# A change to a kernel

A Trainium2 kernel in Tile. Each change is traced through the code before it is run; then its result is given, and at the end why.

## The inputs

From the reference program:

~~~python
D_MODEL = 1024
BATCH = 1
SEQ = 2048
DEPTH = 1
DEC_BATCH = 8
DEC_SEQ = 1
PAST_LEN = 2048
PAGE_SIZE = 128
D_A = 512
HD_A = 64
H_A = D_A // HD_A
KV_A = 2
G_A = H_A // KV_A
WINDOW = 128
N_BUCKETS = 32
MAX_DIST = 128
D_B = 512
H_B = 8
DH_B = D_B // H_B
CHUNK_B = 128
D_C = 512
H_C = 4
DK_TOT = D_C // 2
DK_C = DK_TOT // H_C
DV_C = D_C // H_C
GLA_RANK = 16
GLA_TAU = 16.0
GLA_CHUNK = 64
D_MIX = D_A + D_B + D_C
EPS = 1e-6
NEG = -1e30
SPLITS = [D_A, KV_A * HD_A, KV_A * HD_A, D_A,
          D_B, D_B, D_B,
          DK_TOT, DK_TOT, D_C, D_C, GLA_RANK]
D_IN = sum(SPLITS)
kernel_name = "hymba_swa_gmlp_gla_step"
_first_inputs = setup_inputs
_narrow_inputs = setup_inputs
~~~

The reference program's inputs, by name, type and shape:

~~~text
x_prompt: float32 [1, 2048, 1024]
x_sample: float32 [8, 1, 1024]
state_swa_k: float32 [1, 8, 128, 2, 64]
state_swa_v: float32 [1, 8, 128, 2, 64]
state_gla: float32 [1, 8, 4, 64, 128]
rel_bias: float32 [32, 8]
norm_g: float32 [1, 1024]
w_in: float32 [1, 1024, 4368]
sinks: float32 [1, 8]
spatial_w: float32 [1, 8, 128, 128]
spatial_b: float32 [1, 8, 128]
chunk_ln_g: float32 [1, 512]
chunk_ln_b: float32 [1, 512]
gla_w_up: float32 [1, 16, 256]
gla_b_up: float32 [1, 256]
gla_norm_g: float32 [1, 512]
w_out: float32 [1, 1536, 1024]
final_norm_g: float32 [1024]
~~~

## The kernel

This version passes the check below. Parts that the changes do not touch are left out, as marked.

~~~python
import math
from contextlib import ExitStack
import concourse.bass as bass
import concourse.tile as tile
from concourse import mybir
from concourse._compat import with_exitstack
from concourse.masks import make_identity
F32 = mybir.dt.float32
F16 = mybir.dt.float16
BF16 = mybir.dt.bfloat16
I32 = mybir.dt.int32
U32 = mybir.dt.uint32
AF = mybir.ActivationFunctionType
ALU = mybir.AluOpType
AX = mybir.AxisListType
PSUM = bass.MemoryType.PSUM
DRAM = bass.MemoryType.DRAM
SEQ = 2048
NB = 8
DM = 1024
DMIX = 1536
EPS = 1e-6
NCH = 8
CT = SEQ // NCH
NTILE = SEQ // 128
# ... lines 26 to 36 left out
def hybrid_step_kernel(ctx: ExitStack, tc: tile.TileContext, I, O):
    nc = tc.nc
    V, S, G, PE, SP = nc.vector, nc.scalar, nc.gpsimd, nc.tensor, nc.sync
    cst = ctx.enter_context(tc.tile_pool(name="cst", bufs=1))
    sm = ctx.enter_context(tc.tile_pool(name="sm", bufs=4))
    hp_ = ctx.enter_context(tc.tile_pool(name="hT", bufs=8))
    sl_ = ctx.enter_context(tc.tile_pool(name="slot", bufs=4))
    one = ctx.enter_context(tc.tile_pool(name="one", bufs=1))
    wk = ctx.enter_context(tc.tile_pool(name="wk", bufs=2))
    psp = ctx.enter_context(tc.tile_pool(name="psp", bufs=3, space=PSUM))
    psm = ctx.enter_context(tc.tile_pool(name="psm", bufs=5, space=PSUM))
    dr = ctx.enter_context(tc.tile_pool(name="dr", bufs=1, space=DRAM))
    cnt = [0]
    ONE = ("sinkc", "selc", "sw0", "sla", "slx", "sqd", "ski", "spr")
    WB = {"ph": 1, "yy": 6}
    def nm(s):
        cnt[0] += 1
        return f"{s}_{cnt[0]}"
    def small(shape, dt=F32, tag=None):
        w = 1
        for d in shape[1:]:
            w *= d
        return sm.tile(shape, dt, tag=tag or f"sm{w}", name=nm("sm"), bufs=1 if tag in ONE else 8 if w <= 16 else 4)
    def pbank():
        return psp.tile([128, 512], F32, tag="pp", name=nm("pp"))
    def mbank():
        return psm.tile([128, 512], F32, tag="mx", name=nm("mx"))
    def hbuf(shape, dt):
        return hp_.tile(shape, dt, tag="hT", name=nm("hb"))
    def slot(shape, dt):
        return sl_.tile(shape, dt, tag="slot", name=nm("sl"))
    def w4(tag, shape, dt=F32):
        return wk.tile(shape, dt, tag=tag, name=nm(tag), bufs=WB.get(tag, 2))
    y_d = dr.tile([SEQ + NB, DMIX], F32, name="y_d")
    e_d = dr.tile([8, ETAB], F32, name="e_d")
    hs_d = dr.tile([16, DM], F16, name="hs_d")
    ys_d = dr.tile([16, DMIX], F16, name="ys_d")
    sp_d = dr.tile([NB, DIN], F32, name="sp_d")
    w_in = I["w_in"][0]
    w_out = I["w_out"][0]
    xp = I["x_prompt"][0]
    xs = I["x_sample"].rearrange("b t d -> (b t) d")
    ident = cst.tile([128, 128], F32, name="ident")
    ones = cst.tile([128, 128], F32, name="ones")
    upm = cst.tile([128, 128], F32, name="upm")
    gcol = cst.tile([128, 8], F32, name="gcol")
    gmax2 = cst.tile([128, 1], F32, name="gmax2")
    sinkb = cst.tile([128, 8], F32, name="sinkb")
    hs = cst.tile([128, 8, 16], F16, name="hs")
    LR = cst.tile([128, NTILE, 16], F32, name="LR")
    invs = cst.tile([128, 16], F32, name="invs")
# ... lines 88 to 124 stand in the diff
    INVI = {}
    def prep_slice(name, idx, cols, stage, dst, junk):
        n = sum(w for _, w in cols)
        inv = invs[:, idx:idx + 1]
        INVI[name] = inv
        st = {}
        def load():
            sg = stage()
            st["sg"] = sg
            c = 0
            for off, w in cols:
                for i, (ap, k0, k1) in enumerate(sg):
                    SP.dma_start(out=ap[:, :, c:c + w],
                                 in_=w_in[k0 * 128:k1 * 128, off:off + w].rearrange("(k p) n -> p k n", p=128))
                c += w
        def sq():
            st["dst"] = dst()
            SL[name] = st["dst"]
            acc = small([128, len(st["sg"])])
            for i, (ap, k0, k1) in enumerate(st["sg"]):
                jk = st["dst"][:, 0, k0:k1, :].bitcast(BF16)
                S.activation(out=jk, in_=ap, func=AF.Square, accum_out=acc[:, i:i + 1])
# ... lines 147 to 156 stand in the diff
        def split(a, b):
            def f():
                for ap, k0, k1 in st["sg"]:
                    for k in range(max(a, k0), min(b, k1)):
                        src = ap[:, k - k0, :]
                        hi = st["dst"][:, 0, k, :]
                        lo = st["dst"][:, 1, k, :]
                        gk = st["gs"][:, k:k + 1]
                        S.activation(out=hi, in_=src, func=AF.Copy, scale=gk)
                        V.scalar_tensor_tensor(out=lo, in0=src, scalar=gk, in1=hi, op0=ALU.mult, op1=ALU.subtract)
            return f
        return [load, sq, split(0, 4), split(4, 8)]
    def stage_h(n):
        def f():
            return [(hbuf([128, 4, n], F32), 0, 4), (hbuf([128, 4, n], F32), 4, 8)]
        return f
    def stage_slot(n):
        def f():
            return [(slot([128, 8, n], F32), 0, 8)]
        return f
    def dst_slot(n):
        return lambda: slot([128, 2, 8, n], F16)
    def dst_one(n):
        return lambda: one.tile([128, 2, 8, n], F16, tag="s1", name=nm("s1"))
    hT = {}
    xst = {}
    def h_alloc(c):
        hT[c] = hbuf([128, 2, 8, CT], F16)
    def x_bufs(j):
        if "buf" not in xst:
            xst["buf"] = slot([128, 4096], F32)
        b = xst["buf"][:, j * 2048:(j + 1) * 2048]
        return b[:, 0:DM], b[:, DM:2 * DM].bitcast(F16).rearrange("p (a b) -> p a b", a=2)
    def x_load(t):
# ... lines 191 to 202 stand in the diff
    def h_tile(t):
        c, j = divmod(t, 2)
        if j == 0:
            h_alloc(c)
        xt, xh = x_bufs(j)
        norm_split(xt, xh, 128)
        for hl in range(2):
            SP.dma_start_transpose(out=hT[c][:, hl, :, j * 128:(j + 1) * 128], in_=xh[:, hl, :])
    def hs_prep():
        xt, xh = x_bufs(0)
        xt, xh = xt[:NB], xh[:NB]
        SP.dma_start(out=xt, in_=xs)
        norm_split(xt, xh, NB)
        for hl in range(2):
            SP.dma_start(out=hs_d[hl * 8:(hl + 1) * 8, :], in_=xh[:, hl, :])
        SP.dma_start_transpose(out=hs, in_=hs_d)
    PASSES = ((0, 0), (0, 1), (1, 0))
    def mm_col(name, c0, m, c):
        ps = pbank()
        w, h = SL[name], hT[c]
        n = 0
        for k in range(8):
            for wl, hl in PASSES:
                PE.matmul(ps[:m, :CT], w[:, wl, k, c0:c0 + m], h[:, hl, k, :], start=(n == 0), stop=(n == 23))
                n += 1
        return ps
    def mm_tok(name, c0, n_, c, j):
        ps = pbank()
# ... lines 231 to 241 left out
    def sample_proj(name, n, outs, keep=None):
        w = SL[name]
        nt = (n + 127) // 128
        ps = mbank()
        for ct in range(nt):
# ... lines 247 to 253 left out
        col = keep if keep is not None else sm.tile([128, 4, 8], F32, tag="scol", name=nm("scol"), bufs=2)
        tmp = sm.tile([128, 4, 8], F32, tag="stmp", name=nm("stmp"), bufs=2)
        pv = ps.rearrange("p (a b) -> p a b", b=16)
        inv = INVI[name]
        S.activation(out=tmp[:, :nf, :], in_=pv[:, :nf, 8:16], func=AF.Copy, scale=inv)
        V.scalar_tensor_tensor(out=col[:, :nf, :], in0=pv[:, :nf, 0:8], scalar=inv, in1=tmp[:, :nf, :],
                               op0=ALU.mult, op1=ALU.add)
        if n % 128:
            m = n % 128
            S.activation(out=tmp[:m, nf, :], in_=pv[:m, nf, 8:16], func=AF.Copy, scale=inv[:m])
            V.scalar_tensor_tensor(out=slr, in0=pv[:m, nf, 0:8], scalar=inv[:m], in1=tmp[:m, nf, :],
                                   op0=ALU.mult, op1=ALU.add)
# ... lines 266 to 273 left out
    def startup_consts():
# ... lines 275 to 278 left out
        V.tensor_reduce(out=gm, in_=gcol, axis=AX.X, op=ALU.max, apply_absolute_value=True)
        ps = mbank()
        PE.matmul(ps[:1, 0:128], gm, ident, start=True, stop=True)
        m1 = small([1, 1])
        V.tensor_reduce(out=m1, in_=ps[:1, 0:128], axis=AX.X, op=ALU.max)
# ... lines 284 to 286 left out
        V.tensor_copy(out=g1, in_=ps2[:, 0:1])
        V.tensor_tensor(out=gmax2, in0=g1, in1=g1, op=ALU.mult)
    def late_consts():
# ... lines 290 to 293 left out
        relx = sm.tile([33, 8], F32, tag="relx", name="relx", bufs=1)
# ... lines 295 to 298 left out
        ps = mbank()
        PE.matmul(ps[:8, :ETAB], relx, oh, start=True, stop=True)
        et = w4("yy", [8, ETAB])
        V.tensor_copy(out=et, in_=ps[:8, :ETAB])
# ... lines 303 to 323 left out
        V.tensor_scalar(out=cS, in0=INVI["A0"], scalar1=INVI["A1"], scalar2=0.125 / (QS * QS), op0=ALU.mult, op1=ALU.mult)
        V.tensor_scalar(out=hgA, in0=INVI["A2"], scalar1=0.5, scalar2=None, op0=ALU.mult)
        V.tensor_scalar(out=cA, in0=hgA, scalar1=INVI["A1"], scalar2=1.0 / QS, op0=ALU.mult, op1=ALU.mult)
# ... lines 327 to 352 left out
    def unit_va(c, j):
        def f():
            t = 2 * c + j
            ps = mm_tok("A1", 128, 144, c, j)
            vt = sm.tile([128, 2, 2, 64], F16, tag="vt", name=nm("vt"), bufs=5)
# ... lines 358 to 363 left out
            if t == NTILE - 1:
# ... lines 365 to 382 left out
    def unit_gate(name, hg, c, j):
        def f():
# ... lines 385 to 388 left out
            V.scalar_tensor_tensor(out=g, in0=g, scalar=1.0, in1=ps, op0=ALU.add, op1=ALU.mult)
        return f
    ast = {}
    def a_scores(n, hb):
        def f():
            c, j = divmod(n, 2)
            W = 256 if n else 128
# ... lines 396 to 398 left out
            for pr in range(2):
# ... lines 400 to 407 left out
                V.scalar_tensor_tensor(out=L[:, 2 * pr:2 * pr + 2, :], in0=pv, scalar=cS,
                                       in1=BM["t"][:, h0:h0 + 2, 256 - W:256], op0=ALU.mult, op1=ALU.add)
        return f
    def a_soft(n, hb):
        def f():
# ... lines 413 to 415 left out
            V.tensor_reduce(out=mx, in_=L, axis=AX.X, op=ALU.max)
# ... lines 417 to 419 left out
            V.tensor_scalar(out=nb, in0=m2, scalar1=-1.0, scalar2=PBIAS, op0=ALU.mult, op1=ALU.add)
            sd = small([128, 4])
            V.tensor_tensor(out=sd, in0=sk, in1=nb, op=ALU.add)
            den = small([128, 4])
            for i in range(4):
                S.activation(out=L[:, i, :], in_=L[:, i, :], func=AF.Exp, bias=nb[:, i:i + 1],
                             accum_out=den[:, i:i + 1])
# ... lines 427 to 431 left out
    def a_split(n, hb):
        def f():
            st = ast[n, hb]
            L = st["L"]
            W = 256 if n else 128
# ... lines 437 to 440 left out
            V.tensor_tensor(out=den2, in0=st["den"], in1=st["es"], op=ALU.add)
            if hb == 0:
                rc = sm.tile([128, 8], F32, tag="rc", name=nm("rc"), bufs=3)
# ... lines 444 to 448 left out
            nt = 4 * (W // 128)
            PT = w4("pt", [128, 2, nt, 128], F16)
# ... lines 451 to 484 left out
    def consts_B():
# ... lines 486 to 489 left out
        wsT["bs"] = sm.tile([128, 8], F32, tag="bs", name="bs", bufs=1)
# ... lines 491 to 495 left out
        SP.dma_start(out=bsr, in_=I["spatial_b"][0])
        for q in range(2):
            ps = mbank()
            for i in range(4):
                PE.transpose(ps[:, i * 128:(i + 1) * 128], ws[:, 4 * q + i, :], ident)
            V.tensor_tensor(out=wsT["w"][:, 4 * q:4 * q + 4, :], in0=ps.rearrange("p (a b) -> p a b", a=4),
                            in1=upm.unsqueeze(1).to_broadcast([128, 4, 128]), op=ALU.mult)
        ps = mbank()
        PE.transpose(ps[:, 0:8], bsr, ident[:8, :8])
        V.tensor_copy(out=wsT["bs"], in_=ps[:, 0:8])
    vf = {}
    def unit_vb(c, j):
        def f():
            ps = mm_tok("B0", 0, 512, c, j)
            if j == 0:
                vf[c] = w4("kk", [128, 2, 512])
            S.activation(out=vf[c][:, j, :], in_=ps, func=AF.Copy, scale=INVI["B0"])
        return f
    def unit_ub(c, j):
        def f():
            ps = mm_tok("B2", 0, 512, c, j)
            g = Gt[2 * c + j]
            V.tensor_tensor(out=g, in0=ps, in1=g, op=ALU.mult)
        return f
    def ln_stats(src, p, nt):
        mv = small([p, nt, 2])
        for j in range(nt):
# ... lines 523 to 532 stand in the diff
        def f():
            r, nmr = ln_stats(vf[c], 128, 2)
            for j in range(2):
                S.activation(out=vf[c][:, j, :], in_=vf[c][:, j, :], func=AF.Identity, scale=r[:, j:j + 1],
                             bias=nmr[:, j:j + 1])
        return f
    def b_aff(c):
        def f():
            for j in range(2):
                V.tensor_tensor(out=vf[c][:, j, :], in0=vf[c][:, j, :], in1=wsT["g"], op=ALU.mult)
                V.tensor_tensor(out=vf[c][:, j, :], in0=vf[c][:, j, :], in1=wsT["b"], op=ALU.add)
        return f
    yB = {}
    def b_mix(c, hb):
        def f():
            if hb == 0:
                yB[c] = w4("Lp", [128, 2, 512])
            ps = mbank()
            pv = ps.rearrange("p (a b) -> p a b", a=4)
            for i in range(4):
                h = 4 * hb + i
                PE.matmul(pv[:, i, :], wsT["w"][:, h, :], vf[c][:, :, h * 64:(h + 1) * 64], start=True, stop=True)
            t = w4("yy", [128, 4, 128])
            V.tensor_tensor(out=t, in0=pv, in1=wsT["bs"][:, 4 * hb:4 * hb + 4].unsqueeze(2).to_broadcast([128, 4, 128]),
                            op=ALU.add)
            for j in range(2):
                cs = slice(hb * 256, hb * 256 + 256)
# ... lines 560 to 572 left out
    def c0_up(g):
        def f():
# ... lines 575 to 581 left out
            for hp in range(2):
                ps = mbank()
                PE.matmul(ps, wup[:, hp * 128:(hp + 1) * 128], lrT, start=True, stop=True)
                V.tensor_scalar(out=bh[g][:, hp, :], in0=ps, scalar1=bup[:, hp:hp + 1], scalar2=None, op0=ALU.add)
# ... lines 586 to 596 left out
    def c0_scan(g):
        def f():
            V.scalar_tensor_tensor(out=c0[g], in0=bh[g], scalar=0.0, in1=c0[g], op0=ALU.min, op1=ALU.subtract)
            for hp in range(2):
                for i in range(4):
                    bs_ = slice(i * 128, i * 128 + 128)
                    V.tensor_tensor_scan(out=bh[g][:, hp, bs_], data0=ones, data1=c0[g][:, hp, bs_], initial=0.0,
                                         op0=ALU.mult, op1=ALU.add)
# ... lines 605 to 618 left out
    def consts_C():
# ... lines 620 to 624 left out
        V.tensor_tensor(out=Fs, in0=Bl, in1=Bm, op=ALU.subtract)
        V.tensor_tensor(out=Fs[:, :, 0:15], in0=Fs[:, :, 0:15], in1=Bm[:, :, 1:16], op=ALU.add)
        S.activation(out=Fs, in_=Fs, func=AF.Exp, scale=1.0 / 16.0)
        V.tensor_scalar(out=cq, in0=INVI["C0"], scalar1=0.125, scalar2=None, op0=ALU.mult)
# ... lines 629 to 683 left out
    def c_out(c, j):
        def f():
# ... lines 686 to 697 left out
                    if n:
                        PE.matmul(pv[:, hp, :], QKc[c][rows, 0, hp, sl], gl["Sh"][rows, hp, :], start=False, stop=True)
            ps = mbank()
            pd = ps[:, 0:256].rearrange("p (a b) -> p a b", a=2)
            for par in range(2):
                rows = slice(par * 64, par * 64 + 64)
                for hp in range(2):
                    h = 2 * hp + par
                    PE.matmul(pd[rows, hp, :], gl["kT"][j][:, h * 64:(h + 1) * 64], v[:, h * 128:(h + 1) * 128],
                              start=True, stop=True)
            fb = Fs[:, :, n:n + 1].to_broadcast([128, 2, 128])
            if n:
                V.tensor_tensor(out=gl["Z"], in0=pd, in1=gl["Sh"], op=ALU.add)
                V.tensor_tensor(out=gl["Sh"], in0=gl["Z"], in1=fb, op=ALU.mult)
            else:
                V.tensor_tensor(out=gl["Sh"], in0=pd, in1=fb, op=ALU.mult)
            if n == NTILE - 1:
                for par in range(2):
                    SP.dma_start(out=O["gla_state_prompt"][0, 0].rearrange("(a b) d v -> b d a v", b=2)[par],
                                 in_=gl["Sh"][par * 64:par * 64 + 64])
        return f
    def c_norm(c, j):
        def f():
            n = 2 * c + j
            y0, y1 = w4("yy", [128, 512]), w4("yy", [128, 512])
            sq = y0.rearrange("p (a b) -> p a b", a=4)
# ... lines 724 to 734 stand in the diff
            V.scalar_tensor_tensor(out=y0, in0=y1, scalar=hgC, in1=Gt[n],
                                   op0=ALU.mult, op1=ALU.mult)
            SP.dma_start(out=y_d[n * 128:(n + 1) * 128, 1024:1536], in_=y0)
        return f
    def mixC(c):
        return [[c_kT(c)], [c_att(c, 0)], [c_out(c, 0)], [c_norm(c, 0), c_att(c, 1)], [c_out(c, 1)], [c_norm(c, 1)]]
    wo = {}
    wos = cst.tile([128, 2], F32, name="wos")
    fin = {}
    def wo_sum(i):
        def f():
            st = slot([128, 4, DM], F32)
            SP.dma_start(out=st, in_=w_out[i * 512:(i + 1) * 512, :].rearrange("(k p) n -> p k n", p=128))
            if i == 0:
                fin["acc"] = sm.tile([128, 3], F32, tag="woacc", name="woacc", bufs=1)
            S.activation(out=st, in_=st, func=AF.Square, accum_out=fin["acc"][:, i:i + 1])
# ... lines 751 to 761 stand in the diff
            st = slot([128, 4, DM], F32)
            fin["st", i] = st
            SP.dma_start(out=st, in_=w_out[i * 512:(i + 1) * 512, :].rearrange("(k p) n -> p k n", p=128))
        return f
    def wo_split(i, q):
        def f():
            st = fin["st", i]
            w = hbuf([128, 2, 2, DM], F16)
            wo[2 * i + q] = w
            src = st[:, 2 * q:2 * q + 2, :]
            S.activation(out=w[:, 0], in_=src, func=AF.Copy, scale=wos[:, 0:1])
            V.scalar_tensor_tensor(out=w[:, 1], in0=src, scalar=wos[:, 0:1], in1=w[:, 0], op0=ALU.mult, op1=ALU.subtract)
        return f
    def fin_consts():
        fin["g"] = w4("Lp", [128, DM])
        SP.dma_start(out=fin["g"], in_=I["final_norm_g"].partition_broadcast(128))
    FT = {}
    def f_load(t):
        def f():
            F = slot([128, 4096], F32)
            FT[t] = {"y": F[:, 0:1536], "x": F[:, 1536:2560],
                     "h": F[:, 2560:4096].bitcast(F16).rearrange("p (a b) -> p a b", a=2)}
            SP.dma_start(out=FT[t]["y"], in_=y_d[t * 128:(t + 1) * 128, :])
# ... lines 785 to 796 stand in the diff
                               op0=ALU.mult, op1=ALU.subtract)
    def f_prep(t):
        def f():
            d = FT[t]
            d["inv"] = sm.tile([128, 1], F32, tag="finv", name=nm("finv"), bufs=4)
            y_split(d, 128, d["inv"])
            yT = hbuf([128, 2, 12, 128], F16)
            d["yT"] = yT
            for hl in range(2):
# ... lines 806 to 816 stand in the diff
        def f():
            d = FT[t]
            ps = pbank()
            n = 0
            cs = slice(half * 512, half * 512 + 512)
            for k in range(12):
                for hl, wl in PASSES:
                    PE.matmul(ps, d["yT"][:, hl, k, :], wo[k // 2][:, wl, k % 2, cs], start=(n == 0), stop=(n == 35))
                    n += 1
            V.scalar_tensor_tensor(out=d["x"][:, cs], in0=ps, scalar=d["inv"], in1=d["x"][:, cs],
                                   op0=ALU.mult, op1=ALU.add)
            if half == 1:
                final_norm(d["x"], O["y_prompt"][0, t * 128:(t + 1) * 128, :], d["y"][:, 0:1024], 128)
                FT.pop(t)
        return f
    sa = {}
    def sA_load():
        kp, vp = w4("pt", [128, 8, 128]), w4("pt", [128, 8, 128])
        sa["K"], sa["V"] = kp, vp
        for t, nm_, off in ((kp, "state_swa_k", OFF["ka"]), (vp, "state_swa_v", OFF["va"])):
            SP.dma_start(out=t[1:128], in_=I[nm_][0, :, 1:128].rearrange("t s k d -> s t (k d)"))
            SP.dma_start(out=t[0:1], in_=sp_d[:, off:off + 128].unsqueeze(0))
        for nm_, o_, off in (("state_swa_k", "swa_k_sample", OFF["ka"]), ("state_swa_v", "swa_v_sample", OFF["va"])):
            SP.dma_start(out=O[o_][0, :, 0:127].rearrange("t s k d -> t (s k d)"),
                         in_=I[nm_][0, :, 1:128].rearrange("t s k d -> t (s k d)"))
            SP.dma_start(out=O[o_][0, :, 127].rearrange("t k d -> t (k d)"), in_=sp_d[:, off:off + 128])
# ... lines 843 to 872 left out
    def sA_soft():
        pad = sa["qpad"]
        ps = mbank()
# ... lines 876 to 878 left out
        V.scalar_tensor_tensor(out=L, in0=ps[:64, 0:128], scalar=0.125, in1=sa["bias"], op0=ALU.mult, op1=ALU.add)
        mx = small([64, 1])
        V.tensor_reduce(out=mx, in_=L, axis=AX.X, op=ALU.max)
        m2 = small([64, 1])
        V.tensor_tensor(out=m2, in0=mx, in1=sa["sink"], op=ALU.max)
        nb = small([64, 1])
        V.tensor_scalar(out=nb, in0=m2, scalar1=-1.0, scalar2=None, op0=ALU.mult)
        den, es = small([64, 1]), small([64, 1])
        S.activation(out=L, in_=L, func=AF.Exp, bias=nb, accum_out=den)
        S.activation(out=es, in_=sa["sink"], func=AF.Exp, bias=nb)
        d2, r = small([64, 1]), small([64, 1])
        V.tensor_tensor(out=d2, in0=den, in1=es, op=ALU.add)
        V.reciprocal(out=r, in_=d2)
        P = small([64, 128])
        V.tensor_scalar(out=P, in0=L, scalar1=r, scalar2=None, op0=ALU.mult)
        sa["P"] = P
    def sA_pv():
        pad = sa["ppad"]
        ps = mbank()
        PE.transpose(ps[:, 0:64], sa["P"], ident[:64, :64])
        V.tensor_copy(out=pad.rearrange("p (t c) -> p t c", c=72)[:, :, 0:8],
                      in_=ps[:, 0:64].rearrange("p (t c) -> p t c", c=8))
# ... lines 901 to 904 left out
        V.tensor_scalar(out=o1, in0=ps2[:64, 0:64], scalar1=sa["sel"][:, 0:1], scalar2=None, op0=ALU.mult)
        V.scalar_tensor_tensor(out=o2, in0=ps2[:64, 64:128], scalar=sa["sel"][:, 1:2], in1=o1, op0=ALU.mult, op1=ALU.add)
        th = small([64, 64])
        S.activation(out=th, in_=sa["g"], func=AF.Tanh, scale=0.5)
        V.scalar_tensor_tensor(out=th, in0=th, scalar=1.0, in1=sa["g"], op0=ALU.add, op1=ALU.mult)
        y = small([64, 64])
        V.scalar_tensor_tensor(out=y, in0=o2, scalar=0.5, in1=th, op0=ALU.mult, op1=ALU.mult)
        SP.dma_start(out=bass.AP(tensor=y_d.tensor, offset=SEQ * DMIX, ap=[[DMIX, 8], [64, 8], [1, 64]]), in_=y)
    def sB():
        rows = slot([8, 4, 512], F32)
# ... lines 915 to 922 left out
        r, nmr = ln_stats(rows[:, 0:1, :], 8, 1)
        S.activation(out=v, in_=v, func=AF.Identity, scale=r, bias=nmr)
        V.tensor_tensor(out=v, in0=v, in1=wsT["g"][:8], op=ALU.mult)
        V.tensor_tensor(out=v, in0=v, in1=wsT["b"][:8], op=ALU.add)
# ... lines 927 to 929 left out
        V.tensor_tensor(out=m3, in0=v.rearrange("p (a b) -> p a b", a=8),
                        in1=w0[:, 0, :].unsqueeze(2).to_broadcast([8, 8, 64]), op=ALU.mult)
        V.tensor_tensor(out=m3, in0=m3, in1=w0[:, 1, :].unsqueeze(2).to_broadcast([8, 8, 64]), op=ALU.add)
        u = rows[:, 1, :]
        V.scalar_tensor_tensor(out=u, in0=u, scalar=0.5, in1=mixt, op0=ALU.mult, op1=ALU.mult)
        th = rows[:, 3, :]
        S.activation(out=th, in_=g, func=AF.Tanh, scale=0.5)
        V.scalar_tensor_tensor(out=th, in0=th, scalar=1.0, in1=g, op0=ALU.add, op1=ALU.mult)
        V.tensor_tensor(out=u, in0=u, in1=th, op=ALU.mult)
        SP.dma_start(out=y_d[SEQ:SEQ + NB, 512:1024], in_=u)
    sc = {}
    def sC_la():
        ea = cst.tile([128, 2, 8], F32, name="sea")
        l = small([128, 2, 8], tag="sla")
        xx = small([128, 2, 8], tag="slx")
        ps = mbank()
        for hp in range(2):
            PE.matmul(ps[:, hp * 8:hp * 8 + 8], wup[:, hp * 128:(hp + 1) * 128], slr, start=True, stop=True)
            V.tensor_scalar(out=xx[:, hp, :], in0=ps[:, hp * 8:hp * 8 + 8], scalar1=bup[:, hp:hp + 1], scalar2=None,
                            op0=ALU.add)
        S.activation(out=l, in_=xx, func=AF.Abs)
        S.activation(out=l, in_=l, func=AF.Exp, scale=-1.0)
        sc["l"], sc["x"], sc["ea"] = l, xx, ea
    def sC_ln():
        S.activation(out=sc["l"], in_=sc["l"], func=AF.Ln, bias=1.0)
    def sC_exp():
        l, xx, ea = sc["l"], sc["x"], sc["ea"]
        V.scalar_tensor_tensor(out=l, in0=xx, scalar=0.0, in1=l, op0=ALU.min, op1=ALU.subtract)
        S.activation(out=ea, in_=l, func=AF.Exp, scale=1.0 / 16.0)
        ei = cst.tile([128, 2, 8], F32, name="sei")
# ... lines 960 to 967 stand in the diff
                             in_=I["state_gla"][0, :, 2 * a + e].rearrange("t d v -> d t v"))
                SP.dma_start(out=sc["v"][e * 64:e * 64 + 64, :, a, :],
                             in_=bass.AP(tensor=sp_d.tensor, offset=OFF["vc"] + (2 * a + e) * 128,
                                         ap=[[0, 64], [DIN, 8], [1, 128]]))
        vr, gr = small([32, 128]), small([32, 128])
        gnr = small([32, 128])
        sc["vr"], sc["gr"], sc["gn"] = vr, gr, gnr
        SP.dma_start(out=vr, in_=bass.AP(tensor=sp_d.tensor, offset=OFF["vc"], ap=[[DIN, 8], [128, 4], [1, 128]]))
        SP.dma_start(out=gr, in_=bass.AP(tensor=sp_d.tensor, offset=OFF["gc"], ap=[[DIN, 8], [128, 4], [1, 128]]))
        SP.dma_start(out=gnr, in_=bass.AP(tensor=I["gla_norm_g"].tensor, offset=0, ap=[[0, 8], [128, 4], [1, 128]]))
    def sC_mix():
        q, k = scolC[:, 0:2, :], scolC[:, 2:4, :]
        qd = small([128, 2, 8], tag="sqd")
        V.scalar_tensor_tensor(out=qd, in0=q, scalar=0.125, in1=sc["ea"], op0=ALU.mult, op1=ALU.mult)
        ki = small([128, 2, 8], tag="ski")
# ... lines 983 to 989 stand in the diff
            for e in range(2):
                for hp in range(2):
                    o = hp * 34 + e
                    V.tensor_copy(out=pv[e * 64:e * 64 + 64, :, o], in_=src[e * 64:e * 64 + 64, hp, :])
        ps, pa = mbank(), mbank()
        for t in range(8):
            for hp in range(2):
                i = t * 2 + hp
                PE.matmul(ps[:32, 0:128], pads[:, 0, i * 32:(i + 1) * 32], sc["S"][:, t, hp, :],
                          start=(i == 0), stop=(i == 15))
        for i in range(16):
            PE.matmul(pa[:32, 0:1], pads[:, 1, i * 32:(i + 1) * 32], ones[:, 0:1], start=(i == 0), stop=(i == 15))
        at = small([32, 1])
        V.tensor_copy(out=at, in_=pa[:32, 0:1])
# ... lines 1004 to 1014 stand in the diff
        S.activation(out=th, in_=sc["gr"], func=AF.Tanh, scale=0.5)
        V.scalar_tensor_tensor(out=th, in0=th, scalar=1.0, in1=sc["gr"], op0=ALU.add, op1=ALU.mult)
        y2 = small([32, 128])
        V.scalar_tensor_tensor(out=y2, in0=y, scalar=0.5, in1=th, op0=ALU.mult, op1=ALU.mult)
        SP.dma_start(out=bass.AP(tensor=y_d.tensor, offset=SEQ * DMIX + 1024, ap=[[DMIX, 8], [128, 4], [1, 128]]), in_=y2)
    def sC_state():
        k = scolC[:, 2:4, :]
        for hp in range(2):
            eb = sc["ea"][:, hp, :].unsqueeze(2).to_broadcast([128, 8, 128])
            kb = k[:, hp, :].unsqueeze(2).to_broadcast([128, 8, 128])
            V.tensor_tensor(out=sc["S"][:, :, hp, :], in0=sc["S"][:, :, hp, :], in1=eb, op=ALU.mult)
            V.tensor_tensor(out=sc["v"][:, :, hp, :], in0=sc["v"][:, :, hp, :], in1=kb, op=ALU.mult)
            V.tensor_tensor(out=sc["S"][:, :, hp, :], in0=sc["S"][:, :, hp, :], in1=sc["v"][:, :, hp, :], op=ALU.add)
        for e in range(2):
            for a in range(2):
                SP.dma_start(out=O["gla_state_sample"][0, :, 2 * a + e].rearrange("t d v -> d t v"),
                             in_=sc["S"][e * 64:e * 64 + 64, :, a, :])
    def sF_prep():
        F = slot([128, 4096], F32)
        d = {"y": F[:NB, 0:1536], "x": F[:NB, 1536:2560],
             "h": F[:NB, 2560:4096].bitcast(F16).rearrange("p (a b) -> p a b", a=2)}
        sc["F"] = d
        SP.dma_start(out=d["y"], in_=y_d[SEQ:SEQ + NB, :])
        SP.dma_start(out=d["x"], in_=xs)
        d["inv"] = sm.tile([NB, 1], F32, tag="sfinv", name="sfinv", bufs=1)
        y_split(d, NB, d["inv"])
        for hl in range(2):
            SP.dma_start(out=ys_d[hl * 8:(hl + 1) * 8, :], in_=d["h"][:, hl, :])
        yT = sm.tile([128, 12, 16], F16, tag="ysT", name="ysT", bufs=1)
        d["yT"] = yT
        SP.dma_start_transpose(out=yT, in_=ys_d)
    def sF_unit():
        d = sc["F"]
        ps = mbank()
# ... lines 1049 to 1058 left out
        V.tensor_tensor(out=col, in0=pv[:, :, 0:8], in1=tmp, op=ALU.add)
        for half in range(2):
# ... lines 1061 to 1064 left out
            V.scalar_tensor_tensor(out=d["x"][:, cs], in0=p2[:8, :], scalar=d["inv"], in1=d["x"][:, cs],
                                   op0=ALU.mult, op1=ALU.add)
# ... lines 1067 to 1077 left out
    def merge(*seqs):
        n = max((len(s) for s in seqs), default=0)
        out = []
        for i in range(n):
            out.append([f for s in seqs if i < len(s) for f in s[i]])
        return out
    def spread(steps, at, total):
        out = [[] for _ in range(total)]
        for s, i in zip(steps, at):
            out[min(i, total - 1)].append(s)
        return out
    OP = 0
    if True:
# ... lines 1091 to 1115 left out
        def hp_steps(c):
# ... lines 1117 to 1119 left out
            nx = [(lambda t=t: x_load(t)) for t in (a + 2, b + 2) if t < NTILE]
            return [[], [lambda: h_tile(a)], nx[:1], [lambda: h_tile(b)], nx[1:]]
        for c in range(NCH):
# ... lines 1123 to 1127 left out
            extra = []
            if c == 0:
                extra = hp_steps(1) + hp_steps(2) + hp_steps(3)
            elif c <= 4:
                extra = hp_steps(c + 3)
            if c == 4:
                extra = extra + [[hs_prep]]
            if c == 6:
                extra = merge(extra, spread([
# ... lines 1137 to 1139 left out
            if c == 5:
                extra = merge(extra, spread(prB[0], [0, 4, 6, 8], 9))
            if c == 7:
                extra = merge(extra, spread([prB[1][0], prB[1][1], prB[1][2], prB[1][3], prB[2][0]], [0, 7, 8, 8, 8], 9))
            weave(units, merge(side, extra) or [[]])
        for c in range(NCH):
            units = [unit_vb(c, 0), unit_vb(c, 1), unit_gate("B1", hgB, c, 0), unit_gate("B1", hgB, c, 1),
                     unit_ub(c, 0), unit_ub(c, 1)]
            extra = []
# ... lines 1149 to 1156 left out
            if c == 1:
                extra = spread([sA_load, sA_kT], [1, 4], 6)
            if c == 2:
                extra = spread([sA_soft, sA_pv,
# ... lines 1161 to 1163 left out
            if c == 3:
                extra = spread([sB], [2], 6)
            if c == 4:
                extra = spread([alloc_C, c0_up(0), c0_up(1), c0_exp(0), c0_exp(1), c0_ln((0, 1)), c0_scan(0), c0_scan(1)],
                               [0, 0, 1, 2, 3, 4, 5, 5], 6)
            if c == 5:
                extra = spread([c0_up(2), c0_up(3), c0_exp(2), c0_exp(3), sC_la, c0_ln((2, 3)), sC_ln, c0_scan(2),
                                c0_scan(3), sC_exp],
                               [0, 1, 2, 2, 3, 4, 4, 5, 5, 5], 6)
            if c == 6:
                extra = spread([prC[0][0]], [3], 6)
            if c == 7:
                extra = spread([prC[0][1], prC[0][2], prC[0][3], prC[1][0]], [1, 2, 3, 3], 6)
            weave(units, merge(side, extra) or [[]])
        for c in range(NCH):
            if c == 0:
                for s in mixB(NCH - 1):
                    for f in s:
                        f()
                consts_C()
                c_exp(0)()
            units = [unit_qkc(c, 0, 0), unit_qkc(c, 0, 1), unit_qkc(c, 1, 0), unit_qkc(c, 1, 1),
                     unit_vc(c, 0), unit_vc(c, 1), unit_gc(c, 0), unit_gc(c, 1)]
            side = []
            extra = []
            if c == 0:
                def hgc():
                    V.tensor_scalar(out=hgC, in0=INVI["C2"], scalar1=0.5, scalar2=None, op0=ALU.mult)
                extra = spread(prC[1][1:] + [prC[2][0], prC[2][1], hgc, prC[2][2], prC[2][3]], [0, 0, 1, 1, 3, 3, 4, 4], 8)
            else:
                side = mixC(c - 1)
            if c + 1 < NCH:
                extra = merge(extra, spread([c_exp(c + 1)], [7], 8))
            if c == 1:
                extra = merge(extra, spread([
# ... lines 1199 to 1204 stand in the diff
                i = c - 5
                extra = merge(extra, spread([wo_load(i), wo_split(i, 0), wo_split(i, 1)], [0, 5, 6], 8))
            weave(units, merge(side, extra) or [[]])
# ... lines 1208 to 1230 stand in the diff
        'final_norm_g']
_OUTS = [('y_prompt', (1, 2048, 1024)), ('y_sample', (8, 1, 1024)), ('swa_k_prompt', (1, 1, 128, 2, 64)),
         ('swa_v_prompt', (1, 1, 128, 2, 64)), ('gla_state_prompt', (1, 1, 4, 64, 128)),
         ('swa_k_sample', (1, 8, 128, 2, 64)), ('swa_v_sample', (1, 8, 128, 2, 64)),
         ('gla_state_sample', (1, 8, 4, 64, 128)), ('chunk_v_sample', (1, 8, 1, 512))]
def _consts():
    import numpy as np
    n = np.arange(ETAB)
    dist = 255 - n
    d = np.maximum(dist, 0)
    me = 16
    large = me + (np.log(np.maximum(d, 1) / me) / np.log(128 / me) * (32 - me)).astype(np.int32)
    large = np.minimum(large, 31)
    bucket = np.where(d < me, d, large).astype(np.int32)
    ok = (dist >= 0) & (dist < 128)
    oh = np.zeros((33, ETAB), np.float32)
    oh[bucket[ok], n[ok]] = 1.0
    oh[32, ~ok] = -1e30
    up = np.triu(np.ones((128, 128), np.float32))
    flip = np.ascontiguousarray(np.eye(128, dtype=np.float32)[::-1])
    sel = np.zeros((64, 2), np.float32)
    h = np.arange(64) % 8
    sel[h < 4, 0] = 1.0
    sel[h >= 4, 1] = 1.0
    return {"c_oh": oh, "c_up": up, "c_flip": flip, "c_sel": sel}
def kernel(**inputs):
    import numpy as np
# ... lines 1258 to 1260 left out
    arrays, I, O = {}, {}, {}
    src = {name: np.ascontiguousarray(inputs[name]) for name in _INS}
    src.update(_consts())
    for name, a in src.items():
        arrays[f"in_{name}_dram"] = a
        I[name] = nc.dram_tensor(f"in_{name}_dram", a.shape, mybir.dt.from_np(a.dtype), kind="ExternalInput").ap()
    for i, (name, shape) in enumerate(_OUTS):
        O[name] = nc.dram_tensor(f"out_{i}_dram", shape, F32, kind="ExternalOutput").ap()
# ... lines 1269 to 1272 left out
~~~

## The check

Each version is built for the chip and then run in the instruction-level simulator with its race detector on. The run must end, and the outputs must be finite and agree with the reference within bounds. A version can fail by a data race, a semaphore race, a deadlock, NaN or inf, wrong values, a read of memory that it has not written, or a refusal by the build. The simulator fills memory that was never written with NaN and refuses most reads of bytes that still belong to an earlier tile. Tile gives a tile its slot at its first write; tiles of one tag take their slots in the order in which the code first writes them, while other ready work may be reordered; a deadlock over slots is found when the kernel is built.

## Change 1, to the kernel above

~~~diff
--- before.py
+++ after.py
@@ -88,37 +88,32 @@
     scal = cst.tile([128, 16], F32, name="scal")
     wup = cst.tile([16, 256], F32, name="wup")
     bup = cst.tile([128, 2], F32, name="bup")
-    def rsqrt(v, n):
-        p = v.shape[0]
-        vh = small([p, n])
+    CHB = {1: 10, 2: 3, 4: 4}
+    def chain(p, n):
+        t = sm.tile([p, 8 * n], F32, tag=f"ch{n}", name=nm("ch"), bufs=CHB[n])
+        return [t[:, i * n:(i + 1) * n] for i in range(8)]
+    def rsqrt(ch, n):
+        v, vh, y, b = ch[0], ch[1], ch[2], ch[3]
         V.tensor_scalar(out=vh, in0=v, scalar1=-0.5, scalar2=None, op0=ALU.mult)
-        ti = small([p, n], I32, tag=f"smi{n}")
-        V.tensor_scalar(out=ti, in0=v.bitcast(I32), scalar1=1, scalar2=None, op0=ALU.logical_shift_right)
-        y = small([p, n])
-        V.tensor_scalar(out=y.bitcast(I32), in0=ti, scalar1=-1.0, scalar2=float(0x5F3759DF), op0=ALU.mult, op1=ALU.add)
+        V.tensor_scalar(out=y.bitcast(I32), in0=v.bitcast(I32), scalar1=1, scalar2=None, op0=ALU.logical_shift_right)
+        V.tensor_scalar(out=y.bitcast(I32), in0=y.bitcast(I32), scalar1=-1.0, scalar2=float(0x5F3759DF),
+                        op0=ALU.mult, op1=ALU.add)
         for _ in range(3):
-            b = small([p, n])
             if n == 1:
                 V.scalar_tensor_tensor(out=b, in0=y, scalar=vh, in1=y, op0=ALU.mult, op1=ALU.mult)
             else:
                 V.tensor_tensor(out=b, in0=y, in1=y, op=ALU.mult)
                 V.tensor_tensor(out=b, in0=b, in1=vh, op=ALU.mult)
-            y2 = small([p, n])
-            V.scalar_tensor_tensor(out=y2, in0=b, scalar=1.5, in1=y, op0=ALU.add, op1=ALU.mult)
-            y = y2
+            V.scalar_tensor_tensor(out=y, in0=b, scalar=1.5, in1=y, op0=ALU.add, op1=ALU.mult)
         return y
-    def pow2_scale(T, base_inv, s_out, inv_out):
-        p = T.shape[0]
-        e = small([p, 1], I32, tag="smi1")
-        V.tensor_scalar(out=e, in0=T.bitcast(I32), scalar1=23, scalar2=None, op0=ALU.logical_shift_right)
-        e1 = small([p, 1], I32, tag="smi1")
-        V.tensor_scalar(out=e1, in0=e, scalar1=1.0, scalar2=None, op0=ALU.add)
-        t = small([p, 1], I32, tag="smi1")
-        V.tensor_scalar(out=t, in0=e1, scalar1=1, scalar2=None, op0=ALU.logical_shift_right)
-        si = small([p, 1], I32, tag="smi1")
-        V.tensor_scalar(out=si, in0=t, scalar1=-1.0, scalar2=205.0, op0=ALU.mult, op1=ALU.add)
-        ii = small([p, 1], I32, tag="smi1")
-        V.tensor_scalar(out=ii, in0=t, scalar1=1.0, scalar2=float(base_inv), op0=ALU.mult, op1=ALU.add)
+    def pow2_scale(ch, base_inv, s_out, inv_out):
+        T, e = ch[0].bitcast(I32), ch[1].bitcast(I32)
+        V.tensor_scalar(out=e, in0=T, scalar1=23, scalar2=None, op0=ALU.logical_shift_right)
+        V.tensor_scalar(out=e, in0=e, scalar1=1.0, scalar2=None, op0=ALU.add)
+        V.tensor_scalar(out=e, in0=e, scalar1=1, scalar2=None, op0=ALU.logical_shift_right)
+        si, ii = ch[2].bitcast(I32), ch[3].bitcast(I32)
+        V.tensor_scalar(out=si, in0=e, scalar1=-1.0, scalar2=205.0, op0=ALU.mult, op1=ALU.add)
+        V.tensor_scalar(out=ii, in0=e, scalar1=1.0, scalar2=float(base_inv), op0=ALU.mult, op1=ALU.add)
         V.tensor_scalar(out=s_out.bitcast(I32), in0=si, scalar1=23, scalar2=None, op0=ALU.logical_shift_left)
         V.tensor_scalar(out=inv_out.bitcast(I32), in0=ii, scalar1=23, scalar2=None, op0=ALU.logical_shift_left)
     SL = {}
@@ -147,10 +142,10 @@
             ps = mbank()
             for i in range(len(st["sg"])):
                 PE.matmul(ps[:, 0:1], ones, acc[:, i:i + 1], start=(i == 0), stop=(i == len(st["sg"]) - 1))
-            T = small([128, 1])
-            V.tensor_scalar(out=T, in0=ps[:, 0:1], scalar1=gmax2, scalar2=1e-30, op0=ALU.mult, op1=ALU.max)
-            s = small([128, 1])
-            pow2_scale(T, 39, s, inv)
+            ch = chain(128, 1)
+            V.tensor_scalar(out=ch[0], in0=ps[:, 0:1], scalar1=gmax2, scalar2=1e-30, op0=ALU.mult, op1=ALU.max)
+            s = ch[4]
+            pow2_scale(ch, 39, s, inv)
             gs = sm.tile([128, 8], F32, tag="gs", name=nm("gs"), bufs=3)
             V.tensor_scalar(out=gs, in0=gcol, scalar1=s, scalar2=None, op0=ALU.mult)
             st["gs"] = gs
@@ -191,12 +186,11 @@
         xt, _ = x_bufs(t % 2)
         SP.dma_start(out=xt, in_=xp[t * 128:(t + 1) * 128, :])
     def norm_split(xt, xh, p):
-        ss = small([p, 1])
-        S.activation(out=xh[:, 0, :].bitcast(BF16), in_=xt, func=AF.Square, accum_out=ss)
-        v = small([p, 1])
-        V.tensor_scalar(out=v, in0=ss, scalar1=1.0 / DM, scalar2=EPS, op0=ALU.mult, op1=ALU.add)
-        r = rsqrt(v, 1)
-        rs = small([p, 1])
+        ch = chain(p, 1)
+        S.activation(out=xh[:, 0, :].bitcast(BF16), in_=xt, func=AF.Square, accum_out=ch[4])
+        V.tensor_scalar(out=ch[0], in0=ch[4], scalar1=1.0 / DM, scalar2=EPS, op0=ALU.mult, op1=ALU.add)
+        r = rsqrt(ch, 1)
+        rs = ch[5]
         V.tensor_scalar(out=rs, in0=r, scalar1=1024.0, scalar2=None, op0=ALU.mult)
         S.activation(out=xh[:, 0, :], in_=xt, func=AF.Copy, scale=rs)
         V.scalar_tensor_tensor(out=xh[:, 1, :], in0=xt, scalar=rs, in1=xh[:, 0, :], op0=ALU.mult, op1=ALU.subtract)
@@ -523,10 +517,10 @@
             st6 = small([p, 6])
             V.bn_stats(out=st6, in_=src[:, j, :])
             V.bn_aggr(out=mv[:, j, :], in_=st6)
-        v = small([p, nt])
-        V.tensor_scalar(out=v, in0=mv[:, :, 1], scalar1=EPS, scalar2=None, op0=ALU.add)
-        r = rsqrt(v, nt)
-        nmr = small([p, nt])
+        ch = chain(p, nt)
+        V.tensor_scalar(out=ch[0], in0=mv[:, :, 1], scalar1=EPS, scalar2=None, op0=ALU.add)
+        r = rsqrt(ch, nt)
+        nmr = ch[4]
         V.scalar_tensor_tensor(out=nmr, in0=mv[:, :, 0], scalar=-1.0, in1=r, op0=ALU.mult, op1=ALU.mult)
         return r, nmr
     def b_ln(c):
@@ -724,11 +718,10 @@
             t = y1.rearrange("p (a b) -> p a b", a=4)
             for par in range(2):
                 S.activation(out=sq.rearrange("p (a b) c -> p b a c", b=2)[:, par], in_=ob[n, par], func=AF.Square)
-            ss = small([128, 4])
-            V.tensor_reduce(out=ss, in_=sq, axis=AX.X, op=ALU.add)
-            v = small([128, 4])
-            V.tensor_scalar(out=v, in0=ss, scalar1=1.0 / 128.0, scalar2=EPS, op0=ALU.mult, op1=ALU.add)
-            r = rsqrt(v, 4)
+            ch = chain(128, 4)
+            V.tensor_reduce(out=ch[4], in_=sq, axis=AX.X, op=ALU.add)
+            V.tensor_scalar(out=ch[0], in0=ch[4], scalar1=1.0 / 128.0, scalar2=EPS, op0=ALU.mult, op1=ALU.add)
+            r = rsqrt(ch, 4)
             for par in range(2):
                 rb = r.rearrange("p (a b) -> p b a", b=2)[:, par].unsqueeze(2).to_broadcast([128, 2, 128])
                 V.tensor_tensor(out=t.rearrange("p (a b) c -> p b a c", b=2)[:, par], in0=ob[n, par], in1=rb, op=ALU.mult)
@@ -751,11 +744,10 @@
             if i == 2:
                 ps = mbank()
                 PE.matmul(ps[:, 0:3], ones, fin["acc"], start=True, stop=True)
-                T = small([128, 1])
-                V.tensor_reduce(out=T, in_=ps[:, 0:3], axis=AX.X, op=ALU.add)
-                T2 = small([128, 1])
-                V.tensor_scalar(out=T2, in0=T, scalar1=1e-30, scalar2=None, op0=ALU.max)
-                pow2_scale(T2, 49, wos[:, 0:1], wos[:, 1:2])
+                ch = chain(128, 1)
+                V.tensor_reduce(out=ch[4], in_=ps[:, 0:3], axis=AX.X, op=ALU.add)
+                V.tensor_scalar(out=ch[0], in0=ch[4], scalar1=1e-30, scalar2=None, op0=ALU.max)
+                pow2_scale(ch, 49, wos[:, 0:1], wos[:, 1:2])
         return f
     def wo_load(i):
         def f():
@@ -785,12 +777,11 @@
             SP.dma_start(out=FT[t]["x"], in_=xp[t * 128:(t + 1) * 128, :])
         return f
     def y_split(d, p, inv_out):
-        ss = small([p, 1])
-        S.activation(out=d["h"][:, 0, :].bitcast(BF16), in_=d["y"], func=AF.Square, accum_out=ss)
-        T = small([p, 1])
-        V.tensor_scalar(out=T, in0=ss, scalar1=1e-30, scalar2=None, op0=ALU.max)
-        s, iv = small([p, 1]), small([p, 1])
-        pow2_scale(T, 49, s, iv)
+        ch = chain(p, 1)
+        S.activation(out=d["h"][:, 0, :].bitcast(BF16), in_=d["y"], func=AF.Square, accum_out=ch[4])
+        V.tensor_scalar(out=ch[0], in0=ch[4], scalar1=1e-30, scalar2=None, op0=ALU.max)
+        s, iv = ch[5], ch[6]
+        pow2_scale(ch, 49, s, iv)
         V.tensor_tensor(out=inv_out, in0=iv, in1=wos[:p, 1:2], op=ALU.mult)
         S.activation(out=d["h"][:, 0, :], in_=d["y"], func=AF.Copy, scale=s)
         V.scalar_tensor_tensor(out=d["h"][:, 1, :], in0=d["y"], scalar=s, in1=d["h"][:, 0, :],
@@ -806,11 +797,10 @@
                 SP.dma_start_transpose(out=yT[:, hl], in_=d["h"][:, hl, :])
         return f
     def final_norm(xo, out, junk, p):
-        ss = small([p, 1])
-        S.activation(out=junk, in_=xo, func=AF.Square, accum_out=ss)
-        v = small([p, 1])
-        V.tensor_scalar(out=v, in0=ss, scalar1=1.0 / DM, scalar2=EPS, op0=ALU.mult, op1=ALU.add)
-        r = rsqrt(v, 1)
+        ch = chain(p, 1)
+        S.activation(out=junk, in_=xo, func=AF.Square, accum_out=ch[4])
+        V.tensor_scalar(out=ch[0], in0=ch[4], scalar1=1.0 / DM, scalar2=EPS, op0=ALU.mult, op1=ALU.add)
+        r = rsqrt(ch, 1)
         V.scalar_tensor_tensor(out=junk, in0=xo, scalar=r, in1=fin["g"][:p], op0=ALU.mult, op1=ALU.mult)
         SP.dma_start(out=out, in_=junk)
     def unit_f(t, half):
@@ -960,8 +950,7 @@
         S.activation(out=ei, in_=l, func=AF.Exp, scale=-1.0 / 16.0)
         sc["ei"] = ei
     def sC_load():
-        big = slot([128, 2, 8, 2, 128], F32)
-        sc["S"], sc["v"] = big[:, 0], big[:, 1]
+        sc["S"], sc["v"] = hbuf([128, 8, 2, 128], F32), hbuf([128, 8, 2, 128], F32)
         for e in range(2):
             for a in range(2):
                 SP.dma_start(out=sc["S"][e * 64:e * 64 + 64, :, a, :],
@@ -983,7 +972,7 @@
         V.tensor_tensor(out=ki, in0=k, in1=sc["ei"], op=ALU.mult)
         pr = small([128, 2, 8], tag="spr")
         V.tensor_tensor(out=pr, in0=qd, in1=ki, op=ALU.mult)
-        pads = slot([128, 2, 8 * 68], F32)
+        pads = hbuf([128, 2, 8 * 68], F32)
         G.memset(pads, 0.0)
         for i, src in ((0, qd), (1, pr)):
             pv = pads[:, i, :].rearrange("p (t c) -> p t c", c=68)
@@ -1004,11 +993,10 @@
         o = small([32, 128])
         V.scalar_tensor_tensor(out=o, in0=sc["vr"], scalar=at, in1=ps[:32, 0:128], op0=ALU.mult, op1=ALU.add)
         sq = small([32, 128])
-        ss = small([32, 1])
-        S.activation(out=sq, in_=o, func=AF.Square, accum_out=ss)
-        v = small([32, 1])
-        V.tensor_scalar(out=v, in0=ss, scalar1=1.0 / 128.0, scalar2=EPS, op0=ALU.mult, op1=ALU.add)
-        r = rsqrt(v, 1)
+        ch = chain(32, 1)
+        S.activation(out=sq, in_=o, func=AF.Square, accum_out=ch[4])
+        V.tensor_scalar(out=ch[0], in0=ch[4], scalar1=1.0 / 128.0, scalar2=EPS, op0=ALU.mult, op1=ALU.add)
+        r = rsqrt(ch, 1)
         y = small([32, 128])
         V.scalar_tensor_tensor(out=y, in0=o, scalar=r, in1=sc["gn"], op0=ALU.mult, op1=ALU.mult)
         th = small([32, 128])
@@ -1199,6 +1187,10 @@
                     lambda: sample_proj("C0", 512, [], keep=scolC),
                     lambda: sample_proj("C1", 512, [(0, 512, OFF["vc"])]),
                     lambda: sample_proj("C2", 512, [(0, 512, OFF["gc"])])], [1, 4, 6], 8))
+            if c == 3:
+                extra = merge(extra, spread([sC_load], [0], 8))
+            if c == 4:
+                extra = merge(extra, spread([sC_mix, sC_state], [0, 2], 8))
             if c in (2, 3, 4):
                 extra = merge(extra, spread([wo_sum(c - 2)], [3], 8))
             if c in (5, 6, 7):
@@ -1208,23 +1200,20 @@
         side = mixC(NCH - 1)
         fin_consts()
         f_load(0)()
+        f_load(1)()
         f_prep(0)()
-        f_load(1)()
-        steps = {}
         for t in range(NTILE):
+            if t + 2 < NTILE:
+                f_load(t + 2)()
+            if t + 1 < NTILE and t:
+                f_prep(t + 1)()
             ex = []
             if t == 0:
                 ex = side + [[f_prep(1)]]
-            else:
-                ex = ([[f_load(t + 1)], [f_prep(t + 1)]] if t + 1 < NTILE else [])
             if t == 2:
-                ex = ex + [[sC_load]]
-            if t == 3:
-                ex = ex + [[sC_mix], [sC_state]]
-            if t == 5:
-                ex = ex + [[sF_prep]]
-            if t == 7:
-                ex = ex + [[sF_unit]]
+                ex = [[sF_prep]]
+            if t == 4:
+                ex = [[sF_unit]]
             weave([unit_f(t, 0), unit_f(t, 1)], ex or [[]])
 _INS = ['x_prompt', 'x_sample', 'state_swa_k', 'state_swa_v', 'state_gla', 'rel_bias', 'norm_g', 'w_in', 'sinks',
         'spatial_w', 'spatial_b', 'chunk_ln_g', 'chunk_ln_b', 'gla_w_up', 'gla_b_up', 'gla_norm_g', 'w_out',
~~~

### Trace

1. The diff, in order.
 - `chain(p, n)`: a `[p, 8*n]` F32 tile, tag `ch1`, `ch2` or `ch4`, 10, 3 or 4 buffers, cut into eight column slices. `rsqrt` and `pow2_scale` work in those slices, partly in place.
 - `prep_slice`, `norm_split`, `ln_stats`, `c_norm`, `wo_sum`, `y_split`, `final_norm`, `sC_mix`: their statistics move into a chain.
 - `sC_load`: `S` and `v` become two `hbuf` tiles instead of one `slot`. `pads` becomes an `hbuf`.
 - Pass C: `sC_load` at c=3 step 0; `sC_mix` and `sC_state` at c=4 steps 0 and 2.
 - Tail: `f_load` runs two tiles ahead, `f_prep` one ahead; `sF_prep` moves to t=2, `sF_unit` to t=4.

2. `rsqrt` column by column. v=ch[0], vh=ch[1], y=ch[2], b=ch[3]. `vh` = -0.5v. y takes the shifted bits of v, then `-1.0*y + 0x5F3759DF` in place at the same address, element on element, in the same I32 dtype as the former `ti`. Each of three trips writes b from y and vh, then `out=y, in0=b, in1=y`. Does any trip overwrite an operand still needed? b is rebuilt from y each trip, and vh is written once. The old y is needed only by the instruction that replaces it, at identical addresses. The arithmetic matches the removed code.

3. `pow2_scale`: T=ch[0], e=ch[1], si=ch[2], ii=ch[3]. e is shifted by 23, incremented and shifted by 1; si and ii both read that final e. Outputs: `prep_slice` uses ch[4] and `inv`; `y_split` uses ch[5] and ch[6] while its `ss` is ch[4]; `wo_sum` writes `wos`. No output coincides with a live input. Every column is written before it is read: `accum_out=ch[4]` or the `tensor_reduce` fills ch[4] before ch[0] is formed. ch[7] is never read.

4. Shapes. For n=4, `r` is ch[2], `[128,4]`, contiguous; `r.rearrange("p (a b) -> p b a", b=2)` gives `[128,2,2]` as before. For n=2, `mv[:, :, 1]` is `[p,2]` and matches ch[0]; `r[:, j:j+1]` is a valid slice. For sB (n=1), `scale=r` is `[8,1]`. Slices start at 4-byte multiples, and all operands are SBUF with start partition 0, so the quadrant hazard that the Trainium skill's VectorE page describes for two SBUF inputs does not arise.

5. Can a chain tag run out? Each chain is last read inside the function that made it; in `b_ln`, `r` and `nmr` are read in that same function. A new chain therefore waits only on instructions earlier in code order, which cannot form a cycle. In space, `ch1`, `ch2` and `ch4` cost 320+192+512 bytes per partition, against the `smi` tags removed; growth is well under 1 KiB, and the total cannot be formed from the printed lines.

6. Do the new `hbuf` tiles fit? The `hT` tag has 8 buffers, its largest tiles being 2*8*256*2 = 8192 bytes. `S` and `v` are 8*2*128*4 = 8192 each; `pads` is 2*544*4 = 4352. No enlargement follows.

7. `hT` occupancy in pass C. At its start hT[0] to hT[7] can fill all 8. Chunk c's units are the last readers of hT[c]. At c=3, hT[0], hT[1] and hT[2] have had their last reads in earlier code: three slots, two taken. At c=4, hT[3] is also free: four slots, `S`, `v` and `pads` take three. `pads` ends in `sC_mix`; `S` and `v` end in `sC_state` at step 2. At c=5, `wo_split(0,0)` and `(0,1)` find hT[0..4] free, five slots. By c=7 step 6, six `wo` tiles stand in seven free slots. After the loop, 8-6 = 2 remain for `yT`.

8. `yT` with two slots: `f_prep(0)` takes one and `f_prep(1)`, last in t=0's `ex`, the other. At t=1, `f_prep(2)` precedes `unit_f(1)` and needs the slot of yT0, whose readers were issued at t=0. At t=14, `f_prep(15)` needs yT13's slot, read at t=13. Only earlier instructions are waited on.

9. `slot` has 4 buffers. Before t=0 the C weights have had their last reads at c=7, and `wo_load(2)`'s tile its last read at step 6. F0, F1 and F2 take three. At t=1, F3 fills the fourth. At t=2, F4 takes F0's slot and `sF_prep` then F1's, both finished by then. At t=3, F5 takes F2's; at t=4, F6 takes F3's, with F4, S and F5 alive. `sF_unit` runs at t=4, so at t=5 F7 takes the slot of F4 or S. No load needs a later release.

10. Coverage of tiles: `f_load(t+2)` for t=0 to 13 loads 2 to 15. `f_prep(1)` comes from t=0; t=1 to 14 prepare 2 to 15. `unit_f(t)` always follows its `f_prep`. f_load(14) and f_load(15), issued at t=12 and 13, read rows written by `mixC(7)` at t=0.

11. Do the moved sC reads have writers? `sample_proj` fills `scolC`, `vc` and `gc` at c=1 steps 1, 4, 6; `sC_load` runs at c=3. `sc["ea"]` and `sc["ei"]` come from `sC_exp` in pass B, as `cst` tiles. The `y_d` sample rows come from sA and sB in pass B and from `y2` at c=4, before `sF_prep` at t=2. `wos` is finished by `wo_sum(2)` at c=4 step 3, before any `y_split`. `sp_d` is read through `bass.AP(tensor=sp_d.tensor, ...)`, still naming the same tensor, so the dependency follows that tensor.

12. Tag `sm128`, 4 buffers: `vr`, `gr`, `gnr` now stay live from c=3 to c=4, beside `mixC(2)`. One buffer remains. Does a pass-C function hold two such tiles together? The printed parts of `c_out` and `c_norm` show only `w4` tiles; lines 629 to 683 and 686 to 697 are left out. In `sC_mix`: `o` takes the fourth, `sq` that of `vr` after `o`, `y` that of `sq`, and `th` and `y2` those of `o` and `gn`, read for the last time by `y`. This closes on the printed lines.

13. PSUM: `sC_mix` takes two `mx` banks of 5 at c=4 step 0, beside `c_kT(3)`; `c_norm` of chunk 2 came at c=3 step 5, so its `ob` reads are earlier in code order. `sC_mix` copies or consumes both banks itself. GpSimd only memsets SBUF `pads`, which the rule against PSUM access does not touch.

14. Weighing: no stale column, missing writer or slot cycle was found. The riskiest new access is `S`/`v` in the `hT` tag at c=3; it is closed by `hT[c]` being read only by chunk c's units in pass C, leaving three slots. The residual doubt is `sm128` in the unprinted lines. The forecast is a pass.

Verdict before the run: it passes the check (chance of passing: 82 in 100).

### Result

The version passed the check.

## Why change 1 passed

A near version deadlocked:

~~~text
DeadlockException: Deadlock detected!
Tile sl_1247_10734 (needed by I-10735, InstMemset from kernel.py::977) is waiting for a slot of tag 'slot' of pool 'slot' (bufs=4); all of that tag's slots are held by sl_1221_10435, sl_1228_10545, sl_1235_10655, sl_1239_10670.
If the tiles on a line above must be live at the same time, raise bufs= for their tag or give some of them another tag.
  line 1259, in kernel: with tile.TileContext(nc) as tc:
~~~

From that version to this one:

~~~diff
--- before.py
+++ after.py
@@ -951,6 +951,5 @@
         sc["ei"] = ei
     def sC_load():
-        big = slot([128, 2, 8, 2, 128], F32)
-        sc["S"], sc["v"] = big[:, 0], big[:, 1]
+        sc["S"], sc["v"] = hbuf([128, 8, 2, 128], F32), hbuf([128, 8, 2, 128], F32)
         for e in range(2):
             for a in range(2):
@@ -974,5 +973,5 @@
         pr = small([128, 2, 8], tag="spr")
         V.tensor_tensor(out=pr, in0=qd, in1=ki, op=ALU.mult)
-        pads = slot([128, 2, 8 * 68], F32)
+        pads = hbuf([128, 2, 8 * 68], F32)
         G.memset(pads, 0.0)
         for i, src in ((0, qd), (1, pr)):
@@ -1189,4 +1188,8 @@
                     lambda: sample_proj("C1", 512, [(0, 512, OFF["vc"])]),
                     lambda: sample_proj("C2", 512, [(0, 512, OFF["gc"])])], [1, 4, 6], 8))
+            if c == 3:
+                extra = merge(extra, spread([sC_load], [0], 8))
+            if c == 4:
+                extra = merge(extra, spread([sC_mix, sC_state], [0, 2], 8))
             if c in (2, 3, 4):
                 extra = merge(extra, spread([wo_sum(c - 2)], [3], 8))
@@ -1209,10 +1212,6 @@
                 ex = side + [[f_prep(1)]]
             if t == 2:
-                ex = [[sC_load]]
-            if t == 3:
-                ex = [[sC_mix], [sC_state]]
-            if t == 5:
                 ex = [[sF_prep]]
-            if t == 7:
+            if t == 4:
                 ex = [[sF_unit]]
             weave([unit_f(t, 0), unit_f(t, 1)], ex or [[]])
~~~

The riskiest place is tile slots: tag `slot` has 4 buffers, and `f_load(t + 2)()` now loads two tiles ahead, so `F` tiles t, t+1 and t+2 live together, leaving one slot.

In the near version `big = slot(...)` came at t=2 and `pads = slot(...)` at t=3. By the name counter, the four holders are likely `F` of tiles 3, 4 and 5 plus `big`: sl_1221, sl_1228, sl_1239 and sl_1235. The message names the waiter, I-10735, `G.memset(pads, 0.0)`. `F` of tiles 4 and 5 and `big` are needed by later code: `unit_f(4, ...)`, `unit_f(5, ...)` and `sC_state`. Tile 3's slot is released only after `unit_f(3, 1)`, likely behind `pads` in code order. The rule: all of a tag's slots are held while a first write waits, and none of them can be freed until that write has run.

The passing version takes the state and `pads` from `hbuf` (8 buffers) in pass C. At c=3, the buffers of chunks 0 to 2 are spent and two are taken; at c=4, four are spent and three are taken. In the tail only `sF_prep` takes an extra slot, at t=2, beside tiles 2, 3 and 4: exactly four. `sF_unit` at t=4 finishes with it.

On a chip. No chip run of this version is shown, and a pass in the simulator leaves that open.

The trace in hindsight. The forecast was right. Steps 7 and 9 decide it: the `hT` count at c=3 and c=4, and the `slot` count at t=2 to t=5, both hold on recount.

False: step 4, "all operands are SBUF": `prep_slice` reads `ps[:, 0:1]` and `wo_sum` reads `ps[:, 0:3]`, both from `mbank()`, which is PSUM. Step 3, "fills ch[4] before ch[0] is formed": in `prep_slice` ch[0] is formed from `ps`, and ch[4] is filled afterwards by `pow2_scale`; in `ln_stats` ch[0] is formed from `mv`, and ch[4] is filled afterwards as `nmr`. In both it is still written before it is read. Step 5, "Each chain is last read inside the function that made it": `ln_stats` makes a chain and returns its slices `r` and `nmr`, which `b_ln` and `sB` read; those reads come directly after the call, so the conclusion stands. Step 12, "show only `w4` tiles": the printed part of `c_out` shows an `mbank` bank and no `w4` tile, and `c_norm` also takes a chain; none of these has the tag `sm128`.

The pass settles the doubt of step 12 on `sm128` and the space sum left open in step 5, for the build and simulator. Step 12 rested partly on left-out lines, and step 13 assumed what `ob` holds.

To carry over. When loads of a tag are moved further ahead, count the live tiles at each extra tile of that tag, and check that a slot's last reader precedes the waiting first write in code order.
